# A change to a kernel

A Trainium2 kernel in Tile. Each change is traced through the code before it is run; then its result is given, and at the end why.

## The inputs

From the reference program:

~~~python
D_MODEL = 2048
BATCH = 1
SEQ = 512
DEPTH = 1
N_META = 16
EPS = 1e-6
D_MIX = D_MODEL
GLA_WIDTH = D_MIX // 4
GLA_HEADS = 4
GLA_DV = GLA_WIDTH // GLA_HEADS
GLA_DK = GLA_DV // 2
GLA_RANK = 16
GLA_TAU = 16.0
GLA_CHUNK = 64
DIFF_WIDTH = D_MIX // 4
DIFF_HEADS = 4
DIFF_DV = DIFF_WIDTH // DIFF_HEADS
DIFF_DQK = DIFF_DV // 2
Q_BLOCK = 128
N_BUCKETS = 32
MAX_DISTANCE = 128
SSD_WIDTH = D_MIX // 2
SSD_HEADDIM = 64
SSD_HEADS = SSD_WIDTH // SSD_HEADDIM
SSD_GROUPS = 2
SSD_STATE = 128
SSD_CONV = 5
SSD_CHUNK = 128
SSD_CONV_DIM = SSD_WIDTH + 2 * SSD_GROUPS * SSD_STATE
IN_SIZES = (
    GLA_HEADS * GLA_DK, GLA_HEADS * GLA_DK, GLA_WIDTH, GLA_WIDTH, 2 * GLA_RANK,
    2 * DIFF_HEADS * DIFF_DQK, 2 * DIFF_HEADS * DIFF_DQK, DIFF_WIDTH, DIFF_WIDTH,
    SSD_WIDTH, SSD_CONV_DIM, 2 * SSD_HEADS,
)
IN_TOTAL = sum(IN_SIZES)
kernel_name = 'hybrid_gla_diffattn_ssd_encoder'
_first_inputs = setup_inputs
_narrow_inputs = setup_inputs
~~~

The reference program's inputs, by name, type and shape:

~~~text
x: float32 [1, 512, 2048]
meta_tokens: float32 [16, 2048]
rel_bias: float32 [32, 4]
final_norm_w: float32 [2048]
norm_w: float32 [1, 2048]
w_in: float32 [1, 2048, 6208]
w_out: float32 [1, 2048, 2048]
gla_wa2: float32 [1, 2, 16, 256]
gla_ba: float32 [1, 2, 256]
gla_norm_w: float32 [1, 128]
diff_lambda: float32 [1, 4, 64]
diff_norm_w: float32 [1, 128]
conv_w: float32 [1, 5, 1536]
conv_b: float32 [1, 1536]
ssd_A_log: float32 [1, 2, 16]
ssd_dt_bias: float32 [1, 2, 16]
ssd_D: float32 [1, 16]
ssd_norm_w: float32 [1, 1024]
~~~

## The kernel

This version passes the check below. Parts that the changes do not touch are left out, as marked.

~~~python
from contextlib import ExitStack
import math
import concourse.bass as bass
import concourse.tile as tile
from concourse import mybir
from concourse._compat import with_exitstack
F32 = mybir.dt.float32
F32R = mybir.dt.float32r
U32 = mybir.dt.uint32
AF = mybir.ActivationFunctionType
ALU = mybir.AluOpType
AX = mybir.AxisListType
PSUM = bass.MemoryType.PSUM
DRAM = bass.MemoryType.DRAM
P = 128
NM = 16
S = 512
L = NM + S
HA = NM + 2 * P
HB = L - HA
HL = L // 2
D = 2048
KT = D // P
EPS = 1e-6
NC = 4
C_GQ, C_GK, C_GV, C_GG, C_CODE = 0, 256, 512, 1024, 1536
C_DQ, C_DK, C_DV, C_DG = 1568, 2080, 2592, 3104
C_Z, C_X, C_B, C_C, C_DT = 3616, 4640, 5664, 5920, 6176
NTAB = 1040
LAMBDA_INIT = 0.8 - 0.6 * math.exp(-0.3 * 0)
M_ID, M_LE, M_GE, M_ONE, M_DU, M_GT, M_LT, M_LEC, M_GEC = range(9)
def mm(nc, out, lhsT, rhs, start=True, stop=True):
    nc.tensor.matmul(out, lhsT=lhsT, rhs=rhs, start=start, stop=stop)
@with_exitstack
def encoder_kernel(ctx, tc, x, meta, rel_bias, final_norm_w, norm_w, w_in, w_out, gla_wa2, gla_ba,
                   gla_norm_w, diff_lambda, diff_norm_w, conv_w, conv_b, A_log, dt_bias, ssd_D,
                   ssd_norm_w, masks, umask, onehot, pick, out):
    nc = tc.nc
    ctx.enter_context(nc.allow_low_precision(reason="operands split exactly into two float32r parts"))
    ctx.enter_context(nc.allow_non_contiguous_dma(reason="small parameter rows"))
    const = ctx.enter_context(tc.tile_pool(name="const", bufs=1))
    upool = ctx.enter_context(tc.tile_pool(name="upool", bufs=1))
    wpool = ctx.enter_context(tc.tile_pool(name="wpool", bufs=2))
    wk = ctx.enter_context(tc.tile_pool(name="wk", bufs=1))
    small = ctx.enter_context(tc.tile_pool(name="small", bufs=4))
    dram = ctx.enter_context(tc.tile_pool(name="dram", bufs=1, space=DRAM))
    ps_m = ctx.enter_context(tc.tile_pool(name="ps_m", bufs=4, space=PSUM))
    ps_b = ctx.enter_context(tc.tile_pool(name="ps_b", bufs=4, space=PSUM))
    def pm():
        return ps_m.tile([P, 512], F32, name="pm", tag="pm")
    def pb():
        return ps_b.tile([P, 512], F32, name="pb", tag="pb")
    BUFS = {"ya": 12, "o": 8, "st": 12, "ev": 4, "w": 8}
    def slot(tag, shape=None, dt=F32, name=None):
        return wk.tile(shape or [P, 532], dt, name=name or tag, tag=tag, bufs=BUFS[tag])
    def cpy(out, in_, **kw):
        nc.scalar.activation(out, in_, AF.Copy, **kw)
    tt = nc.vector.tensor_tensor
    ts_ = nc.vector.tensor_scalar
    stt = nc.vector.scalar_tensor_tensor
    gtt = nc.gpsimd.tensor_tensor
    xv = x.rearrange("b (t p) d -> (b t) p d", p=P)
    xt = {}
    def load_x(t):
        for j in range(4):
            xt[t, j] = slot("ya" if t < 2 else "o", [P, 512], name="xt")
            nc.sync.dma_start(xt[t, j], xv[t][:, j * 512:(j + 1) * 512])
    warm = const.tile([P, 1], F32, name="warm")
    nc.vector.memset(warm, 0.0)
    nc.scalar.activation(warm, warm, AF.Exp)
    zp = const.tile([P, 15, 64], F32, name="zp")
    nc.vector.memset(zp, 0.0)
    vz = [zp[:, 2 * i:2 * i + 2].rearrange("p a b -> p (a b)") for i in range(4)]
    wz = [zp[:, 8 + 2 * i:10 + 2 * i].rearrange("p a b -> p (a b)") for i in range(2)]
    kz = [zp[:, 12 + i] for i in range(2)]
    ez = [zp[:, 14, NM * i:NM * i + NM] for i in range(4)]
    XE = const.tile([96, 512], F32R, name="XE")
    BE = const.tile([96, P], F32R, name="BE")
    RB = const.tile([96, 4], F32R, name="RB")
    cpy(XE, zp[0:96, 0:8].rearrange("p a b -> p (a b)"))
    cpy(BE, vz[0][0:96])
    cpy(RB, vz[0][0:96, 0:4])
    for i in range(2):
        mt = wpool.tile([P, 1024], F32, name="mt", tag="whi" if i else "wlo")
        nc.gpsimd.memset(mt, 0.0)
        nc.sync.dma_start(mt[0:NM], meta[:, i * 1024:(i + 1) * 1024])
        for j in range(2):
            xt[4, 2 * i + j] = mt[:, j * 512:(j + 1) * 512]
    load_x(0)
    mtile = const.tile([P, 5, P], F32, name="masks")
    nc.sync.dma_start(mtile[:, M_ID], masks[M_ID])
    ident = mtile[:, M_ID, :]
    load_x(1)
    vecs = slot("st", [92, P], name="vecs")
    nc.sync.dma_start(vecs[0:16], norm_w.rearrange("o (k p) -> (o k) p", p=P))
    nc.sync.dma_start(vecs[16:76], conv_w.rearrange("o k (j p) -> (o k j) p", p=P))
    nc.sync.dma_start(vecs[76:88], conv_b.rearrange("o (j p) -> (o j) p", p=P))
    nc.sync.dma_start(vecs[88:92].rearrange("h (z k) -> h z k", z=2),
                        gla_ba.rearrange("o z (h k) -> (o h) z k", h=4))
    mhalf = const.tile([P, 8], F32, name="mhalf")
    nc.gpsimd.memset(mhalf, -0.5)
    def rstd(ss, n, cols, rows=P):
        v = small.tile([P, 8], F32, name="rs_v", tag="rs_v")
        r = small.tile([P, 8], F32, name="rs_r", tag="rs_r")
        ts_(v[0:rows, 0:cols], ss, 1.0 / n, EPS, ALU.mult, ALU.add)
        gtt(r[0:rows, 0:cols], v[0:rows, 0:cols], mhalf[0:rows, 0:cols], ALU.pow)
        return r
    def wtile(shape, dt, name, tag):
        if tag is None:
            return wpool.tile(shape, dt, name=name, tag=name)
        return slot(tag, shape, dt, name=name)
    def wsplit(parts, shape, raw_tag=None, tag=None):
        raw = wtile(shape, F32, "wraw", raw_tag)
        for dst, src in parts(raw):
            nc.sync.dma_start(dst, src)
        hi = wtile(shape, F32R, "whi", tag)
        lo = wtile(shape, F32R, "wlo", tag)
        with tc.high_priority():
            cpy(hi, raw)
            tt(lo, raw, hi.bitcast(F32), ALU.subtract)
        return hi, lo
    win = w_in.rearrange("o (k p) c -> p (o k) c", p=P)
    wout = w_out.rearrange("o (k p) c -> p (o k) c", p=P)
    def t1_weights(c0, nk, tag):
        out_ = []
        for k0 in range(0, KT, 8):
            raw = wpool.tile([P, 8, P], F32, name="wraw")
            nc.sync.dma_start(raw, win[:, k0:k0 + 8, c0:c0 + P])
            for i in range(0, 8, nk):
                hi = slot(tag, [P, nk, P], F32R, name="whi")
                lo = slot(tag, [P, nk, P], F32R, name="wlo")
                cpy(hi, raw[:, i:i + nk])
                tt(lo, raw[:, i:i + nk], hi.bitcast(F32), ALU.subtract)
                out_.append((hi, lo))
        return out_
    def t1_half(acc, ws, hf):
        nk = KT // len(ws)
        o, us = (acc[0][:, 0:HA], slice(0, HA)) if hf == 0 else (acc[1][:, 0:HB], slice(HA, L))
        for k in range(KT):
            hi, lo = ws[k // nk]
            for n, (wt, ur) in enumerate(((hi, uh[k]), (hi, ul[k]), (lo, uh[k]))):
                mm(nc, o, wt[:, k % nk, :], ur[:, us], k == 0 and n == 0, k == KT - 1 and n == 2)
    def t1(cols, tokens=True):
        acc = (pm(), pm()) if tokens else (pm(),)
        for kc in range(2):
            ks = slice(kc * 8, kc * 8 + 8)
            c0 = cols[0][0]
            hi, lo = wsplit(lambda raw: [(raw, win[:, ks, c0:c0 + P])], [P, 8, P])
            for kk in range(8):
                k = kc * 8 + kk
                for n, (wt, ur) in enumerate(((hi, uh[k]), (hi, ul[k]), (lo, uh[k]))):
                    first = k == 0 and n == 0
                    last = k == KT - 1 and n == 2
                    if tokens:
                        mm(nc, acc[0][:, 0:HA], wt[:, kk, :], ur[:, 0:HA], first, last)
                        mm(nc, acc[1][:, 0:HB], wt[:, kk, :], ur[:, HA:L], first, last)
                    else:
                        mm(nc, acc[0], wt[:, kk, :], ur[:, NM:L], first, last)
        return acc if tokens else acc[0]
    def take(dst, acc, rows=slice(0, P), **kw):
        cpy(dst[rows, 0:HA], acc[0][rows, 0:HA], **kw)
        cpy(dst[rows, HA:L], acc[1][rows, 0:HB], **kw)
    def t2(src, c0, ah, al, off, order=tuple(range(KT)), nk=2):
        acc = [pm() for _ in range(NC)]
        for n in range(0, KT, nk):
            k0 = order[n]
            hi, lo = wsplit(lambda raw: [(raw, src[:, k0:k0 + nk, c0:c0 + 512])], [P, nk, 512])
            for t in range(NC):
                ts = slice(off + t * P, off + (t + 1) * P)
                for kk in range(nk):
                    k = k0 + kk
                    first = n == 0 and kk == 0
                    last = n == KT - nk and kk == nk - 1
                    mm(nc, acc[t], ah[k][:, ts], hi[:, kk, :], first, False)
                    mm(nc, acc[t], ah[k][:, ts], lo[:, kk, :], False, False)
                    mm(nc, acc[t], al[k][:, ts], hi[:, kk, :], False, last)
        return acc
    def v4(ap):
        return ap.rearrange("p (a b) -> p a b", a=4)
    uh = [upool.tile([P, L], F32R, name=f"uh{k}", tag=f"uh{k}") for k in range(KT)]
    ul = [upool.tile([P, L], F32R, name=f"ul{k}", tag=f"ul{k}") for k in range(KT)]
    b_w = t1_weights(C_B, 4, "st")
    comb_w = []
    for k0 in (0, 8):
        raw = slot("ev", [P, 8, 64], name="wraw")
        for i, c0 in enumerate((C_CODE, C_DT)):
            nc.sync.dma_start(raw[:, :, 32 * i:32 * i + 32], win[:, k0:k0 + 8, c0:c0 + 32])
        w_ = wpool.tile([P, 8, P], F32R, name="whi")
        cpy(w_[:, :, 0:64], raw)
        tt(w_[:, :, 64:P], raw, w_[:, :, 0:64].bitcast(F32), ALU.subtract)
        comb_w.append(w_)
    load_x(2)
    load_x(3)
    def comb_half(acc, hf):
        o, us = (acc[0][:, 0:HA], slice(0, HA)) if hf == 0 else (acc[1][:, 0:HB], slice(HA, L))
        for k in range(KT):
            for n, ur in enumerate((uh[k], ul[k])):
                mm(nc, o, comb_w[k // 8][:, k % 8, :], ur[:, us], k == 0 and n == 0, k == KT - 1 and n == 1)
    vt = const.tile([P, 92], F32, name="vt")
    pv = pb()
    nc.tensor.transpose(pv[:, 0:92], vecs, ident[0:92, 0:92])
    nc.vector.tensor_copy(vt, pv[:, 0:92])
    nw = vt[:, 0:16]
    gba = vt[:, 88:92]
    def normalize(t):
        rows = NM if t == 4 else P
        ss = small.tile([P, 1], F32, name="ss")
        ssq = small.tile([P, 5], F32, name="ssq", bufs=5)
        nc.gpsimd.memset(ssq[:, 4:5], EPS)
        for j in range(4):
            scr = slot("w")
            if j < (2 if t < 2 else 3):
                nc.scalar.activation(scr[0:rows, 0:512], xt[t, j][0:rows], AF.Square, scale=D ** -0.5,
                                     accum_out=ssq[0:rows, j:j + 1])
            else:
                nc.vector.tensor_tensor_reduce(scr[0:rows, 0:512], xt[t, j][0:rows], xt[t, j][0:rows], 1.0 / D, 0.0,
                                               ALU.mult, ALU.add, ssq[0:rows, j:j + 1])
        nc.vector.tensor_reduce(ss[0:rows], ssq[0:rows], AX.X, ALU.add)
        r = small.tile([P, 1], F32, name="r")
        gtt(r[0:rows], ss[0:rows], mhalf[0:rows, 0:1], ALU.pow)
        for j in range(4):
            if j == 3:
                cpy(xt[t, j][0:rows], xt[t, j][0:rows], scale=r[0:rows, 0:1])
            else:
                ts_(xt[t, j][0:rows], xt[t, j][0:rows], r[0:rows, 0:1], None, ALU.mult)
    def features(parts, us):
        for k in range(KT):
            pt = pb()
            n = 0
            for t in parts:
                nc.tensor.transpose(pt[:, n:n + P], xt[t, k // 4][:, (k % 4) * P:(k % 4 + 1) * P], ident)
                n += NM if t == 4 else P
            cpy(uh[k][:, us], pt[:, 0:n], scale=nw[:, k:k + 1])
            stt(ul[k][:, us], pt[:, 0:n], nw[:, k:k + 1], uh[k][:, us].bitcast(F32), ALU.mult, ALU.subtract)
    for t in (4, 0, 1):
        normalize(t)
    features((4, 0, 1), slice(0, HA))
    comb_ps, b_ps = (pm(), pm()), (pm(), pm())
    t1_half(b_ps, b_w, 0)
    comb_half(comb_ps, 0)
    for t in (2, 3):
        normalize(t)
    features((2, 3), slice(HA, L))
    t1_half(b_ps, b_w, 1)
    comb_half(comb_ps, 1)
    ut = const.tile([P, P], U32, name="umask")
    nc.sync.dma_start(ut, umask)
    row32 = const.tile([P, 80], F32, name="row32")
    nc.sync.dma_start(row32[:, 0:32], dt_bias.rearrange("o z h -> o (z h)").broadcast_to([P, 32]))
    nc.sync.dma_start(row32[:, 32:64], A_log.rearrange("o z h -> o (z h)").broadcast_to([P, 32]))
    nc.sync.dma_start(row32[:, 64:80], ssd_D.broadcast_to([P, 16]))
    gn = const.tile([P, 2, P], F32, name="gn")
    nc.sync.dma_start(gn[:, 0], gla_norm_w.broadcast_to([P, P]))
    nc.sync.dma_start(gn[:, 1], diff_norm_w.broadcast_to([P, P]))
    ts_(gn[:, 0], gn[:, 0], 0.5, None, ALU.mult)
    ts_(gn[:, 1], gn[:, 1], 1.0 - LAMBDA_INIT, 0.5, ALU.mult, ALU.mult)
    nc.sync.dma_start(mtile[:, 1:5], masks[1:5].rearrange("m p q -> p m q"))
    mstr = slot("w", [P, 4, P], name="mstr")
    nc.sync.dma_start(mstr, masks[5:9].rearrange("m p q -> p m q"))
    pks = slot("w", [P, 32], name="pks")
    nc.sync.dma_start(pks, pick.rearrange("p z h -> p (z h)"))
    pkr = const.tile([P, 32], F32R, name="pkr")
    cpy(pkr, pks)
    cwx = const.tile([P, 5, 8], F32, name="cwx")
    cwb = const.tile([P, 5, 4], F32, name="cwb")
    cvv = vt[:, 16:76].rearrange("p (k j) -> p k j", j=12)
    cbb = const.tile([P, 12], F32, name="cbb")
    ts_(cwx, cvv[:, :, 0:8], 0.25, None, ALU.mult)
    ts_(cwb, cvv[:, :, 8:12], 0.5, None, ALU.mult)
    ts_(cbb[:, 0:8], vt[:, 76:84], 0.25, None, ALU.mult)
    ts_(cbb[:, 8:12], vt[:, 84:88], 0.5, None, ALU.mult)
    comb = const.tile([P, L], F32, name="comb")
    nc.gpsimd.memset(comb[64:P], 0.0)
    for acc, us, n in ((comb_ps[0], slice(0, HA), HA), (comb_ps[1], slice(HA, L), HB)):
        cpy(comb[0:64, us], acc[64:P, 0:n])
        tt(comb[0:64, us], acc[0:64, 0:n], comb[0:64, us], ALU.add)
    ptd = pb()
    for c in range(NC):
        nc.tensor.transpose(ptd[:, c * P:(c + 1) * P], comb[:, NM + c * P:NM + (c + 1) * P], ident)
    ptm = pb()
    nc.tensor.transpose(ptm[0:NM, 0:P], comb[:, 0:NM], ident)
    CS = const.tile([96, L], F32R, name="CS")
    cpy(CS[0:32], comb[0:32])
    cpy(CS[64:96], comb[0:32])
    tt(CS[32:64], comb[0:32], CS[0:32].bitcast(F32), ALU.subtract)
    dts = slot("w", [P, 3, 5, 32], name="dts")
    dtx, sp_e, sp_u = dts[:, 0], dts[:, 1], dts[:, 2]
    nc.gpsimd.memset(dtx, 0.0)
    tt(dtx[:, 0:4], v4(ptd)[:, :, 32:64], row32[:, None, 0:32].broadcast_to([P, 4, 32]), ALU.add)
    tt(dtx[0:NM, 4], ptm[0:NM, 32:64], row32[0:NM, 0:32], ALU.add)
    sp_l = slot("w", [P, 5, 32], name="sp_l")
    dtt = const.tile([P, 5, 32], F32, name="dtt")
    nc.scalar.activation(sp_e, dtx, AF.Abs)
    nc.scalar.activation(sp_e, sp_e, AF.Exp, scale=-1.0)
    ts_(sp_u, sp_e, 1.0, None, ALU.add)
    nc.scalar.activation(sp_l, sp_u, AF.Ln)
    stt(sp_e, sp_u, -1.0, sp_e, ALU.add, ALU.subtract)
    nc.scalar.activation(sp_u, sp_l, AF.Exp, scale=-1.0)
    tt(sp_e, sp_e, sp_u, ALU.mult)
    tt(sp_l, sp_l, sp_e, ALU.subtract)
    stt(dtt, dtx, 0.0, sp_l, ALU.max, ALU.add)
    ea = const.tile([P, 32], F32, name="ea")
    nc.scalar.activation(ea, row32[:, 32:64], AF.Exp)
    at = const.tile([P, 5, 32], F32, name="at")
    stt(at, dtt, -1.0, ea[:, None, :].broadcast_to([P, 5, 32]), ALU.mult, ALU.mult)
    pd = pb()
    for j, (m, z) in enumerate(((M_GT, 0), (M_LE, 0), (M_LT, 1), (M_GE, 1), (M_ONE, 0), (M_ONE, 1))):
        mm(nc, pd[:, j * 64:(j + 1) * 64], mstr[:, m - M_GT] if m >= M_GT else mtile[:, m, :],
           at[:, 0:4, z * 16:z * 16 + 16])
    mm(nc, pd[0:NM, 384:400], mstr[0:NM, 0, 0:NM], at[0:NM, 4, 0:16])
    dec = const.tile([P, 6, 4, 16], F32, name="dec")
    nc.scalar.activation(dec.rearrange("p a b c -> p (a b c)"), pd[:, 0:384], AF.Exp)
    Xs = const.tile([P, 2, 4, 16], F32, name="Xs")
    px = pb()
    for z in range(2):
        mm(nc, px[:, z * 64:(z + 1) * 64], mstr[:, 2 + z], at[:, 0:4, z * 16:z * 16 + 16])
    ts_(Xs[:, 0].rearrange("p c h -> p (c h)"), px[:, 0:64], -1.0, None, ALU.mult)
    nc.vector.tensor_copy(Xs[:, 1].rearrange("p c h -> p (c h)"), px[:, 64:128])
    Xr = slot("w", [P, S], F32R, name="Xr")
    for z in range(2):
        px = pb()
        for c in range(NC):
            mm(nc, px[0:32, c * P:(c + 1) * P], at[:, c, :], mstr[:, 2 + z])
        zs = slice(32 * z, 32 * z + 32)
        cpy(Xr[zs], px[0:32])
        tt(Xr[64 + 32 * z:96 + 32 * z], px[0:32], Xr[zs].bitcast(F32), ALU.subtract)
    xem = const.tile([NM, 16], F32, name="xem")
    nc.scalar.activation(xem, pd[0:NM, 384:400], AF.Exp)
    tt(xem, xem, dtt[0:NM, 4, 0:16], ALU.mult)
    xef = const.tile([P, 2, 4, 16], F32, name="xef")
    tt(xef[:, 0], dtt[:, 0:4, 0:16], dec[:, 0], ALU.mult)
    tt(xef[:, 1], dtt[:, 0:4, 16:32], dec[:, 2], ALU.mult)
    dtd = const.tile([P, 4, 16], F32, name="dtd")
    tt(dtd, dtt[:, 0:4, 0:16], dtt[:, 0:4, 16:32], ALU.subtract)
    def conv_tile(j, tag, cps=None):
# ... lines 336 to 342 left out
        acc = slot(tag, [P, L], name="acc")
# ... lines 344 to 347 left out
        nc.scalar.activation(th, acc, AF.Tanh, scale=2.0 if j < 8 else 1.0)
        stt(acc, th, 1.0, acc, ALU.add, ALU.mult)
        return acc
    def hb(ap):
        return ap[:, :, None].broadcast_to([ap.shape[0], ap.shape[1], 64])
    def h3(ap):
        return ap.rearrange("p (h d) -> p h d", d=64)
    def bc(ap):
        return ap[:, :, None].broadcast_to([P, 4, P])
    scd = const.tile([P, 2, NC], F32, name="scd")
    dfac = const.tile([P, NC, 16], F32, name="dfac")
    yacc = {}
    def ssd_decay(g):
# ... lines 361 to 378 left out
        return em
    def halves(src, hi, lo):
        cpy(hi, src)
        tt(lo, src, hi.bitcast(F32), ALU.subtract)
    def mm3(out, a, b):
        mm(nc, out, a[0], b[0], True, False)
        mm(nc, out, a[0], b[1], False, False)
        mm(nc, out, a[1], b[0], False, True)
    def ssd_group(g, em):
        BT = conv_tile(8 + g, "st", b_ps if g == 0 else None)
        CT = conv_tile(10 + g, "st")
# ... lines 390 to 392 left out
        def cs(c):
            return slice(0, NM) if c == 4 else slice(NM + c * P, NM + (c + 1) * P)
        Bt = [slot("st", [P, 4, P], F32R, name="Bt") for _ in range(2)]
        pt = pb()
# ... lines 397 to 401 left out
        pt = pb()
# ... lines 403 to 407 left out
        pt = pb()
# ... lines 409 to 411 left out
        for c in range(NC):
            junk = small.tile([P, P], F32, name="junk", bufs=2)
# ... lines 414 to 446 left out
        def yoff(z, c, S0):
            p_ = pb()
            Ss = [slot("w", [P, 512], F32R, name="Ss") for _ in range(2)]
            halves(S0, *Ss)
            mm3(p_, [c_[:, cs(c)] for c_ in CTs], Ss)
            t_ = slot("w", [P, 512], name="yo")
            tt(h3(t_), h3(p_), hb(dec[:, 1 + 2 * z, c, G8]), ALU.mult)
            gtt(yacc[g, c], yacc[g, c], t_, ALU.add)
# ... lines 455 to 480 left out
        pt = pb()
# ... lines 482 to 485 left out
        pt = pb()
# ... lines 487 to 489 left out
    WA = const.tile([96, 4, P], F32R, name="WA")
# ... lines 491 to 498 left out
    F, B = slice(0, 64), slice(64, 128)
    og = [slot("o", [P, 512], name="og") for _ in range(NC)]
    def flat(tl):
        return tl.rearrange("p c t -> p (c t)")
    def decays(h, reset):
        t_ = slot("w", [P, L], name="gt")
        G = slot("w", [P, L], name="G")
        for hf in range(2):
# ... lines 507 to 511 left out
        nc.scalar.activation(t_, t_, AF.Exp, scale=-1.0)
        nc.scalar.activation(t_, t_, AF.Ln, bias=1.0)
        X = slot("w", [P, L], name="X")
# ... lines 515 to 517 left out
        tot = small.tile([P, 4], F32, name="tot", tag="tot")
        mid = small.tile([P, 4], F32, name="mid", tag="mid")
        sin = small.tile([P, 4], F32, name="sin", tag="sin")
        gdec = small.tile([P, 4], F32, name="gdec", tag="gdec")
        zr = small.tile([P, 4], F32, name="zr", tag="zr")
# ... lines 523 to 528 left out
        nc.scalar.activation(sin, sin, AF.Exp, scale=1.0 / 16)
        nc.scalar.activation(gdec, tot, AF.Exp, scale=1.0 / 16)
        nc.vector.tensor_copy(zr[F], tot[F])
        nc.gpsimd.memset(zr[B], 0.0)
        E = [slot("st", [P, 4, P], name=f"E{i}") for i in range(3)]
# ... lines 534 to 540 left out
        nc.scalar.activation(Em, Em, AF.Exp, scale=1.0 / 16)
        return E, Em, sin, gdec
    def gla_decays(p):
        reset = slot("w", [P, L], name="reset")
        nc.gpsimd.memset(reset, 1.0)
        nc.gpsimd.memset(reset[:, 0:1], 0.0)
        for c in range(NC):
            nc.gpsimd.memset(reset[:, NM + c * P:NM + c * P + 1], 0.0)
        return [decays(2 * p + i, reset) for i in range(2)]
    def gla_pair(p, dd):
# ... lines 551 to 555 left out
        cpy(qf, qps, scale=0.125)
# ... lines 557 to 576 left out
        for i in range(2):
            E = dd[i][0]
# ... lines 579 to 581 left out
            tt(flat(E[0]), flat(E[0]), qd, ALU.mult)
        after = gla_decays(1) if p == 0 else None
        for i in range(2):
            h = 2 * p + i
            E, Em, sin, gdec = dd[i]
            ko, km = kout[i]
            v, vm = tok(t1([(C_GV + h * P, P, 0)]), "ya", (NM, 0), "gv", vz[h])
            Sp = slot("w", [P, 4, P], name="Sp")
            nc.gpsimd.memset(Sp[B, 3], 0.0)
            pt = pb()
            mm(nc, pt[0:64, 0:P], km, vm)
            nc.vector.tensor_copy(Sp[F, 0], pt[0:64, 0:P])
            pc = pb()
            for c in range(4):
                mm(nc, pc[:, c * P:(c + 1) * P], ko[:, c], v[:, c])
            for c in range(3):
                stt(Sp[F, c + 1], Sp[F, c], gdec[F, c:c + 1], pc[F, c * P:(c + 1) * P], ALU.mult, ALU.add)
            for c in (3, 2, 1):
                stt(Sp[B, c - 1], Sp[B, c], gdec[B, c:c + 1], pc[B, c * P:(c + 1) * P], ALU.mult, ALU.add)
            tt(Sp, Sp, bc(sin), ALU.mult)
            pf_, pk_ = pb(), pb()
            H0, H1 = slice(0, 64), slice(64, 128)
            for c in range(4):
                pf, pk = pf_[:, c * P:(c + 1) * P], pk_[:, c * P:(c + 1) * P]
                for out_, z, m, n in ((pf, F, H0, H1), (pf, F, H1, H1), (pk, B, H0, H0), (pk, B, H1, H0),
                                      (pf, F, H0, H0), (pk, B, H1, H1)):
                    mm(nc, out_[m, n], E[1][z, c, m], E[0][z, c, n])
            A = slot("w", [P, 4, P], name="A")
            tt(A[H0], v4(pf_[H0]), mtile[H0, None, M_DU, :].broadcast_to([64, 4, P]), ALU.mult)
            tt(A[H1, :, H1], v4(pf_[H1])[:, :, H1], mtile[H1, None, M_DU, H1].broadcast_to([64, 4, 64]), ALU.mult)
            cpy(A[H1, :, H0], v4(pk_[H1])[:, :, H0])
            for hh in (H0, H1):
                nc.vector.copy_predicated(A[hh, :, hh], ut[hh, None, hh].broadcast_to([64, 4, 64]),
                                          v4(pk_[hh])[:, :, hh])
            po = pb()
# ... lines 617 to 619 left out
            ss = small.tile([P, 4], F32, name="ssd4")
            for c in range(4):
                junk = small.tile([P, P], F32, name="junk", bufs=2)
                nc.scalar.activation(junk, po[:, c * P:(c + 1) * P], AF.Square, accum_out=ss[:, c:c + 1])
            r = rstd(ss, P, 4)
            for c in range(4):
                ts_(og[c][:, h * P:(h + 1) * P], po[:, c * P:(c + 1) * P], r[:, c:c + 1], None, ALU.mult)
        return after
    dd = gla_decays(0)
    def silu2(g):
        th = slot("ev", [P, 512], name="th")
        nc.scalar.activation(th, g, AF.Tanh, scale=0.5)
        stt(th, th, 1.0, g, ALU.add, ALU.mult)
        return th
    for g in range(2):
        snw = slot("st", [P, 512], name="snw")
        nc.gpsimd.dma_start(snw, ssd_norm_w[:, g * 512:(g + 1) * 512].broadcast_to([P, 512]))
        acc = t2(win, C_Z + g * 512, uh, ul, NM)
        for c in range(NC):
            s_ = silu2(acc[c])
            y = yacc[g, c]
            tt(y, y, s_, ALU.mult)
            ss = small.tile([P, 1], F32, name="ss")
            nc.scalar.activation(s_, y, AF.Square, accum_out=ss)
            r = rstd(ss, 512, 1)
            stt(y, y, r[:, 0:1], snw, ALU.mult, ALU.mult)
    gla_pair(1, gla_pair(0, dd))
    rb = small.tile([32, 4], F32, name="rb")
    nc.gpsimd.dma_start(rb, rel_bias)
    cpy(RB[0:32], rb)
    tt(RB[32:64], rb, RB[0:32].bitcast(F32), ALU.subtract)
    tabd = dram.tile([4, NTAB], F32, name="tabd")
    for i in range(0, NTAB, 512):
        n = min(512, NTAB - i)
        oh = slot("w", [96, 512], name="oh")
        nc.gpsimd.dma_start(oh[:, 0:n], onehot[:, i:i + n])
        ohr = slot("w", [96, 512], F32R, name="ohr")
        cpy(ohr[:, 0:n], oh[:, 0:n])
        p_ = pb()
        mm(nc, p_[0:4, 0:n], RB, ohr[:, 0:n])
        tb = slot("w", [4, 512], name="tb")
        nc.vector.tensor_copy(tb[:, 0:n], p_[0:4, 0:n])
        nc.gpsimd.dma_start(tabd[:, i:i + n], tb[:, 0:n])
    tabr = dram.tile([4, P, NTAB], F32, name="tabr")
    for h in range(4):
        nc.gpsimd.dma_start(tabr[h], tabd[h:h + 1, :].broadcast_to([P, NTAB]))
    lp = slot("w", [P, 4, 64], name="lp")
    nc.gpsimd.dma_start(lp.rearrange("p a b -> p (a b)"),
                        diff_lambda.rearrange("o a b -> o (a b)").broadcast_to([P, 256]))
    ls = const.tile([P, 4], F32, name="ls")
    for i in range(2):
        tt(lp[:, 2 * i], lp[:, 2 * i], lp[:, 2 * i + 1], ALU.mult)
        nc.vector.tensor_reduce(ls[:, i:i + 1], lp[:, 2 * i], AX.X, ALU.add)
    nc.scalar.activation(ls[:, 0:2], ls[:, 0:2], AF.Exp)
    stt(ls[:, 2:3], ls[:, 1:2], -LAMBDA_INIT, ls[:, 0:1], ALU.add, ALU.subtract)
    nlam = ls[:, 2:3]
    vd = [tok(t1([(C_DV + h * P, P, 0)]), "ya", (0, 512), "vd", vz[h]) for h in range(4)]
    od = [slot("ya", [P, 512], name="od") for _ in range(NC)]
    def attention(h):
        bt = wk.tile([P, 912], F32, name="bt", tag="bt", bufs=1)
        r0 = tabr[h, 0:1, 0:1]
        nc.gpsimd.dma_start(bt, bass.AP(tensor=r0.tensor, offset=r0.offset + 127, ap=[[NTAB - 1, P], [1, 912]]))
        kps = t1([(C_DK + h * P, P, 0)])
        kh = [slot("st", [P, L], F32R, name="kh") for _ in range(2)]
        kl = [slot("st", [P, L], F32R, name="kl") for _ in range(2)]
        AB = [(slice(64 * i, 64 * i + 64), slice(64 - 64 * i, 128 - 64 * i)) for i in range(2)]
        for i, (a, b) in enumerate(AB):
            for ps, us, n in ((kps[0], slice(0, HA), HA), (kps[1], slice(HA, L), HB)):
                for r_ in (a, b):
                    cpy(kh[i][r_, us], ps[a, 0:n])
                    tt(kl[i][r_, us], ps[a, 0:n], kh[i][a, us].bitcast(F32), ALU.subtract)
        qps = t1([(C_DQ + h * P, P, 0)], tokens=False)
        qs = [slot("st", [P, S], F32R, name="qs") for _ in range(2)]
        for i, (a, b) in enumerate(AB):
            cpy(qs[i][a], qps[a], scale=0.125)
            stt(qs[i][b], qps[a], 0.125, qs[i][a].bitcast(F32), ALU.mult, ALU.subtract)
        return bt, kh, kl, qs
    def softmax(h, b, src):
        bt, kh, kl, qs = src
        bs = slice(b * P, (b + 1) * P)
        sm = small.tile([P, 8], F32, name="sm")
        pr = []
        for i in range(2):
            p = slot("w", [P, L], name="p")
            for hf in range(2):
                hs = slice(hf * HL, (hf + 1) * HL)
                ps = pb()
                mm(nc, ps[:, 0:HL], qs[i][:, bs], kh[i][:, hs], True, False)
                mm(nc, ps[:, 0:HL], qs[i][:, bs], kl[i][:, hs], False, True)
                b0 = P * (3 - b) + hf * HL
                nc.vector.tensor_tensor_reduce(p[:, hs], ps[:, 0:HL], bt[:, b0:b0 + HL], 1.0, -3.0e38,
                                               ALU.add, ALU.max, sm[:, 2 * hf + i:2 * hf + i + 1])
            pr.append(p)
        tt(sm[:, 4:6], sm[:, 0:2], sm[:, 2:4], ALU.max)
        ts_(sm[:, 4:6], sm[:, 4:6], -1.0, None, ALU.mult)
        for i in range(2):
            nc.scalar.activation(pr[i], pr[i], AF.Exp, bias=sm[:, 4 + i:5 + i], accum_out=sm[:, 6 + i:7 + i])
        rr = small.tile([P, 4], F32, name="rr")
# ... lines 718 to 721 left out
    def values(h, b, w_, rr):
        v, vm = vd[h]
        pt = pb()
# ... lines 725 to 735 left out
        junk = small.tile([P, P], F32, name="junk", bufs=2)
        ss = small.tile([P, 1], F32, name="ss")
# ... lines 738 to 752 left out
        acc = t2(win, col, uh, ul, NM)
# ... lines 754 to 758 left out
    for k in korder:
        pt = pb()
# ... lines 761 to 763 left out
        mh[k] = upool.tile([P, S], F32R, name=f"mh{k}", tag=f"uh{k}")
        ml[k] = upool.tile([P, S], F32R, name=f"ml{k}", tag=f"ul{k}")
# ... lines 766 to 775 left out
    hss = const.tile([P, 4, 5], F32, name="hss")
    nc.gpsimd.memset(hss[:, :, 3], EPS)
    ov = out.rearrange("(t p) d -> t p d", p=P)
    def residual(t, b, acc):
        tt(hx[t, b], acc, hx[t, b], ALU.add)
        junk = slot("ev", [P, 512], name="junk")
        nc.scalar.activation(junk, hx[t, b], AF.Square, scale=D ** -0.5, accum_out=hss[:, t, b:b + 1])
    def out_products(o, t, k, hi, lo, first, last):
        ts = slice(t * P, (t + 1) * P)
        mm(nc, o, mh[k][:, ts], hi, first, False)
        mm(nc, o, mh[k][:, ts], lo, False, False)
        mm(nc, o, ml[k][:, ts], hi, False, last)
    for b in range(3):
        acc = t2(wout, b * 512, mh, ml, 0, korder)
# ... lines 790 to 793 left out
    acc = [pm() for _ in range(NC)]
# ... lines 795 to 797 left out
        k0 = korder[n]
# ... lines 799 to 811 left out
    for t in range(NC):
        for k, hi, lo in kept:
            out_products(acc[t], t, k, hi, lo, False, k == korder[-1])
        with tc.high_priority():
            tt(hx[t, 3], acc[t], hx[t, 3], ALU.add)
            junk = slot("ev", [P, 512], name="junk")
            ss = small.tile([P, 1], F32, name="ss")
            nc.vector.tensor_tensor_reduce(junk, hx[t, 3], hx[t, 3], 1.0 / D, hss[:, t, 4:5], ALU.mult, ALU.add, ss)
            r = small.tile([P, 1], F32, name="r")
# ... lines 821 to 827 left out
_INS = ['x', 'meta_tokens', 'rel_bias', 'final_norm_w', 'norm_w', 'w_in', 'w_out', 'gla_wa2', 'gla_ba',
# ... lines 829 to 834 left out
    masks = np.stack([r == c, r <= c, r >= c, r + c >= 0, r + c >= 0, r > c, r < c,
                      (r <= c) * 1.0 - (r < 64), (r >= c) * 1.0 - (r >= 64)]).astype(np.float32)
    masks[M_DU] = 1.0 + np.eye(P, dtype=np.float32)
# ... lines 838 to 846 left out
    pick = np.zeros((P, 2, 16), np.float32)
# ... lines 848 to 851 left out
def build(arrays):
    import concourse.bacc as bacc
    nc = bacc.Bacc("TRN2", target_bir_lowering=False, num_devices=1, dynamic_dma_scratch_size=8192)
    args = [nc.dram_tensor(k, v.shape, mybir.dt.from_np(v.dtype), kind="ExternalInput").ap()
            for k, v in arrays.items()]
    args.append(nc.dram_tensor("out_0_dram", (S, D), F32, kind="ExternalOutput").ap())
    with tile.TileContext(nc, schedule_with_timeline_sim=True) as tc:
        encoder_kernel(tc, *args)
    return nc
def kernel(**inputs):
    import numpy as np
    from concourse.bass_utils import run_bass_kernel_spmd
    arrays = {f"in_{k}_dram": np.ascontiguousarray(inputs[k]) for k in _INS}
    arrays.update({f"in_{k}_dram": v for k, v in _consts().items()})
    nc = build(arrays)
    r = run_bass_kernel_spmd(nc, [arrays], core_ids=[0])
    return r.results[0]["out_0_dram"].reshape(1, S, D)
~~~

## The check

Each version is built for the chip and then run in the instruction-level simulator with its race detector on. The run must end, and the outputs must be finite and agree with the reference within bounds. A version can fail by a data race, a semaphore race, a deadlock, NaN or inf, wrong values, a read of memory that it has not written, or a refusal by the build. The simulator fills memory that was never written with NaN and refuses most reads of bytes that still belong to an earlier tile. Tile gives a tile its slot at its first write; tiles of one tag take their slots in the order in which the code first writes them, while other ready work may be reordered; a deadlock over slots is found when the kernel is built. The race detector takes semaphore waits and drains, with what follows from them, as order. Queue order serves between TensorE's matmuls and transposes, except in the row-tile case below; on another engine it does not order a compute instruction's write after an earlier compute instruction's read, whatever the distance. It also counts as data races, when nothing orders them, two engines on one PSUM bank and 32-partition quadrant, reads included; two matmuls from different row tiles of one tiling mode into one bank and quadrant; and two Pool instructions in which different Q7 cores both read or both write the same 16 partitions, the cores being counted from each operand's start partition. A wait on an engine's compute instruction covers its earlier compute instructions. Most reads of SBUF or PSUM bytes last written under another tensor's name are refused, padding included.

## Change 1, to the kernel above

~~~diff
--- before.py
+++ after.py
@@ -61,15 +61,7 @@
     gtt = nc.gpsimd.tensor_tensor
     xv = x.rearrange("b (t p) d -> (b t) p d", p=P)
     xt = {}
-    def load_x(t):
-        for j in range(4):
-            xt[t, j] = slot("ya" if t < 2 else "o", [P, 512], name="xt")
-            nc.sync.dma_start(xt[t, j], xv[t][:, j * 512:(j + 1) * 512])
-    warm = const.tile([P, 1], F32, name="warm")
-    nc.vector.memset(warm, 0.0)
-    nc.scalar.activation(warm, warm, AF.Exp)
     zp = const.tile([P, 15, 64], F32, name="zp")
-    nc.vector.memset(zp, 0.0)
     vz = [zp[:, 2 * i:2 * i + 2].rearrange("p a b -> p (a b)") for i in range(4)]
     wz = [zp[:, 8 + 2 * i:10 + 2 * i].rearrange("p a b -> p (a b)") for i in range(2)]
     kz = [zp[:, 12 + i] for i in range(2)]
@@ -77,28 +69,7 @@
     XE = const.tile([96, 512], F32R, name="XE")
     BE = const.tile([96, P], F32R, name="BE")
     RB = const.tile([96, 4], F32R, name="RB")
-    cpy(XE, zp[0:96, 0:8].rearrange("p a b -> p (a b)"))
-    cpy(BE, vz[0][0:96])
-    cpy(RB, vz[0][0:96, 0:4])
-    for i in range(2):
-        mt = wpool.tile([P, 1024], F32, name="mt", tag="whi" if i else "wlo")
-        nc.gpsimd.memset(mt, 0.0)
-        nc.sync.dma_start(mt[0:NM], meta[:, i * 1024:(i + 1) * 1024])
-        for j in range(2):
-            xt[4, 2 * i + j] = mt[:, j * 512:(j + 1) * 512]
-    load_x(0)
-    mtile = const.tile([P, 5, P], F32, name="masks")
-    nc.sync.dma_start(mtile[:, M_ID], masks[M_ID])
-    ident = mtile[:, M_ID, :]
-    load_x(1)
-    vecs = slot("st", [92, P], name="vecs")
-    nc.sync.dma_start(vecs[0:16], norm_w.rearrange("o (k p) -> (o k) p", p=P))
-    nc.sync.dma_start(vecs[16:76], conv_w.rearrange("o k (j p) -> (o k j) p", p=P))
-    nc.sync.dma_start(vecs[76:88], conv_b.rearrange("o (j p) -> (o j) p", p=P))
-    nc.sync.dma_start(vecs[88:92].rearrange("h (z k) -> h z k", z=2),
-                        gla_ba.rearrange("o z (h k) -> (o h) z k", h=4))
     mhalf = const.tile([P, 8], F32, name="mhalf")
-    nc.gpsimd.memset(mhalf, -0.5)
     def rstd(ss, n, cols, rows=P):
         v = small.tile([P, 8], F32, name="rs_v", tag="rs_v")
         r = small.tile([P, 8], F32, name="rs_r", tag="rs_r")
@@ -121,25 +92,6 @@
         return hi, lo
     win = w_in.rearrange("o (k p) c -> p (o k) c", p=P)
     wout = w_out.rearrange("o (k p) c -> p (o k) c", p=P)
-    def t1_weights(c0, nk, tag):
-        out_ = []
-        for k0 in range(0, KT, 8):
-            raw = wpool.tile([P, 8, P], F32, name="wraw")
-            nc.sync.dma_start(raw, win[:, k0:k0 + 8, c0:c0 + P])
-            for i in range(0, 8, nk):
-                hi = slot(tag, [P, nk, P], F32R, name="whi")
-                lo = slot(tag, [P, nk, P], F32R, name="wlo")
-                cpy(hi, raw[:, i:i + nk])
-                tt(lo, raw[:, i:i + nk], hi.bitcast(F32), ALU.subtract)
-                out_.append((hi, lo))
-        return out_
-    def t1_half(acc, ws, hf):
-        nk = KT // len(ws)
-        o, us = (acc[0][:, 0:HA], slice(0, HA)) if hf == 0 else (acc[1][:, 0:HB], slice(HA, L))
-        for k in range(KT):
-            hi, lo = ws[k // nk]
-            for n, (wt, ur) in enumerate(((hi, uh[k]), (hi, ul[k]), (lo, uh[k]))):
-                mm(nc, o, wt[:, k % nk, :], ur[:, us], k == 0 and n == 0, k == KT - 1 and n == 2)
     def t1(cols, tokens=True):
         acc = (pm(), pm()) if tokens else (pm(),)
         for kc in range(2):
@@ -179,88 +131,198 @@
         return ap.rearrange("p (a b) -> p a b", a=4)
     uh = [upool.tile([P, L], F32R, name=f"uh{k}", tag=f"uh{k}") for k in range(KT)]
     ul = [upool.tile([P, L], F32R, name=f"ul{k}", tag=f"ul{k}") for k in range(KT)]
-    b_w = t1_weights(C_B, 4, "st")
-    comb_w = []
-    for k0 in (0, 8):
+    mtile = const.tile([P, 5, P], F32, name="masks")
+    ident = mtile[:, M_ID, :]
+    vt = const.tile([P, 92], F32, name="vt")
+    nw = vt[:, 0:16]
+    gba = vt[:, 88:92]
+    warm = const.tile([P, 1], F32, name="warm")
+    pkr = const.tile([P, 32], F32R, name="pkr")
+    ssq, rx = {}, {}
+    def load_x(t):
+        for j in range(4):
+            xt[t, j] = slot("ya" if t < 2 else "o", [P, 512], name="xt")
+            nc.sync.dma_start(xt[t, j], xv[t][:, j * 512:(j + 1) * 512])
+    def square(t, j, eng):
+        rows = NM if t == 4 else P
+        scr = slot("w")
+        if eng == "A":
+            nc.scalar.activation(scr[0:rows, 0:512], xt[t, j][0:rows], AF.Square, scale=D ** -0.5,
+                                 accum_out=ssq[t][0:rows, j:j + 1])
+        else:
+            nc.vector.tensor_tensor_reduce(scr[0:rows, 0:512], xt[t, j][0:rows], xt[t, j][0:rows], 1.0 / D, 0.0,
+                                           ALU.mult, ALU.add, ssq[t][0:rows, j:j + 1])
+    def root(t):
+        rows = NM if t == 4 else P
+        ss = small.tile([P, 1], F32, name="ss")
+        nc.vector.tensor_reduce(ss[0:rows], ssq[t][0:rows], AX.X, ALU.add)
+        rx[t] = small.tile([P, 1], F32, name="r")
+        gtt(rx[t][0:rows], ss[0:rows], mhalf[0:rows, 0:1], ALU.pow)
+    def scale(t, j, eng):
+        rows = NM if t == 4 else P
+        ap = xt[t, j][0:rows]
+        if eng == "A":
+            cpy(ap, ap, scale=rx[t][0:rows, 0:1])
+        else:
+            (nc.vector if eng == "V" else nc.gpsimd).tensor_scalar(ap, ap, rx[t][0:rows, 0:1], None, ALU.mult)
+    b_raw, b_w, comb_raw, comb_w = [], [], [], []
+    def load_b():
+        raw = wpool.tile([P, 8, P], F32, name="wraw")
+        k0 = 8 * len(b_raw)
+        nc.sync.dma_start(raw, win[:, k0:k0 + 8, C_B:C_B + P])
+        b_raw.append(raw)
+    def split_b():
+        n = len(b_w)
+        raw = b_raw[n // 2][:, 4 * (n % 2):4 * (n % 2) + 4]
+        hi = slot("st", [P, 4, P], F32R, name="whi")
+        lo = slot("st", [P, 4, P], F32R, name="wlo")
+        cpy(hi, raw)
+        tt(lo, raw, hi.bitcast(F32), ALU.subtract)
+        b_w.append((hi, lo))
+    def load_comb():
         raw = slot("ev", [P, 8, 64], name="wraw")
+        k0 = 8 * len(comb_raw)
         for i, c0 in enumerate((C_CODE, C_DT)):
-            nc.sync.dma_start(raw[:, :, 32 * i:32 * i + 32], win[:, k0:k0 + 8, c0:c0 + 32])
+            nc.scalar.dma_start(raw[:, :, 32 * i:32 * i + 32], win[:, k0:k0 + 8, c0:c0 + 32])
+        comb_raw.append(raw)
+    def split_comb():
+        raw = comb_raw[len(comb_w)]
         w_ = wpool.tile([P, 8, P], F32R, name="whi")
         cpy(w_[:, :, 0:64], raw)
         tt(w_[:, :, 64:P], raw, w_[:, :, 0:64].bitcast(F32), ALU.subtract)
         comb_w.append(w_)
-    load_x(2)
-    load_x(3)
-    def comb_half(acc, hf):
-        o, us = (acc[0][:, 0:HA], slice(0, HA)) if hf == 0 else (acc[1][:, 0:HB], slice(HA, L))
+    comb_ps, b_ps = (pm(), pm()), (pm(), pm())
+    US = (slice(0, HA), slice(HA, L))
+    BL = ((4, 0, 1), (2, 3))
+    pts = {}
+    def turn(hf, k, parts):
+        if (hf, k) not in pts:
+            pts[hf, k] = pb()
+        n = 0
+        for t in BL[hf]:
+            if t in parts:
+                nc.tensor.transpose(pts[hf, k][:, n:n + P], xt[t, k // 4][:, (k % 4) * P:(k % 4 + 1) * P], ident)
+            n += NM if t == 4 else P
+    def parts_of_u(hf, k):
+        us, n = US[hf], (HA, HB)[hf]
+        pt = pts[hf, k]
+        cpy(uh[k][:, us], pt[:, 0:n], scale=nw[:, k:k + 1])
+        stt(ul[k][:, us], pt[:, 0:n], nw[:, k:k + 1], uh[k][:, us].bitcast(F32), ALU.mult, ALU.subtract)
+    def prod_b(hf, k):
+        o = b_ps[hf][:, 0:(HA, HB)[hf]]
+        hi, lo = b_w[k // 4]
+        for n, (wt, ur) in enumerate(((hi, uh[k]), (hi, ul[k]), (lo, uh[k]))):
+            mm(nc, o, wt[:, k % 4, :], ur[:, US[hf]], k == 0 and n == 0, k == KT - 1 and n == 2)
+    def prod_comb(hf, k):
+        o = comb_ps[hf][:, 0:(HA, HB)[hf]]
+        for n, ur in enumerate((uh[k], ul[k])):
+            mm(nc, o, comb_w[k // 8][:, k % 8, :], ur[:, US[hf]], k == 0 and n == 0, k == KT - 1 and n == 1)
+    vecs = slot("st", [92, P], name="vecs")
+    pks = slot("w", [P, 32], name="pks")
+    with tc.manual_schedule():
+        load_x(0)
+        nc.scalar.dma_start(ident, masks[M_ID])
+        nc.scalar.dma_start(vecs[0:16], norm_w.rearrange("o (k p) -> (o k) p", p=P))
+        nc.scalar.dma_start(vecs[16:76], conv_w.rearrange("o k (j p) -> (o k j) p", p=P))
+        nc.scalar.dma_start(vecs[76:88], conv_b.rearrange("o (j p) -> (o j) p", p=P))
+        nc.scalar.dma_start(vecs[88:92].rearrange("h (z k) -> h z k", z=2),
+                            gla_ba.rearrange("o z (h k) -> (o h) z k", h=4))
+        nc.vector.memset(zp, 0.0)
+        for i in range(2):
+            mt = wpool.tile([P, 1024], F32, name="mt", tag="whi" if i else "wlo")
+            nc.gpsimd.memset(mt, 0.0)
+            nc.scalar.dma_start(mt[0:NM], meta[:, i * 1024:(i + 1) * 1024])
+            for j in range(2):
+                xt[4, 2 * i + j] = mt[:, j * 512:(j + 1) * 512]
+        nc.gpsimd.memset(mhalf, -0.5)
+        nc.vector.memset(warm, 0.0)
+        nc.scalar.activation(warm, warm, AF.Exp)
+        load_x(1)
+        for t in range(5):
+            ssq[t] = small.tile([P, 5], F32, name="ssq", bufs=5)
+            nc.gpsimd.memset(ssq[t][:, 4:5], EPS)
+        load_b()
+        load_x(2)
+        load_b()
+        load_x(3)
+        cpy(XE, zp[0:96, 0:8].rearrange("p a b -> p (a b)"))
+        cpy(BE, vz[0][0:96])
+        cpy(RB, vz[0][0:96, 0:4])
+        square(0, 0, "A")
+        square(0, 2, "V")
+        square(0, 1, "A")
+        square(0, 3, "V")
+        root(0)
+        load_comb()
+        load_comb()
+        nc.scalar.dma_start(pks, pick.rearrange("p z h -> p (z h)"))
+        pv = pb()
+        nc.tensor.transpose(pv[:, 0:92], vecs, ident[0:92, 0:92])
+        square(4, 0, "A")
+        square(4, 2, "V")
+        square(4, 1, "A")
+        square(4, 3, "V")
+        root(4)
+        nc.vector.tensor_copy(vt, pv[:, 0:92])
+        scale(0, 0, "V")
+        scale(0, 1, "A")
+        scale(0, 2, "V")
+        for j in range(4):
+            scale(4, j, "P")
+        LEAD = 3
+        for k in range(LEAD):
+            turn(0, k, (4, 0))
+        square(1, 0, "A")
+        square(1, 2, "V")
+        square(1, 1, "A")
+        square(1, 3, "V")
+        root(1)
+        scale(0, 3, "A")
+        split_b()
+        scale(1, 0, "V")
+        scale(1, 1, "A")
+        for k in range(LEAD):
+            turn(0, k, (1,))
+        todo = [lambda: scale(1, 2, "V"), lambda: split_b(), lambda: scale(1, 3, "A"),
+                lambda: split_comb(), lambda: square(2, 0, "A"), lambda: split_b(),
+                lambda: square(2, 2, "V"), lambda: square(2, 1, "A"), lambda: square(2, 3, "V"),
+                lambda: split_b(), lambda: root(2), lambda: split_comb(),
+                lambda: [scale(2, j, "P") for j in range(4)], lambda: square(3, 0, "A"),
+                lambda: square(3, 2, "V"), lambda: square(3, 1, "A"), lambda: square(3, 3, "V"),
+                lambda: root(3), lambda: [scale(3, j, "P") for j in range(2)],
+                lambda: scale(3, 2, "V"), lambda: scale(3, 3, "A")]
+        CLAG = 6
+        for k in range(KT + CLAG):
+            if k < KT:
+                parts_of_u(0, k)
+                if k + LEAD < KT:
+                    turn(0, k + LEAD, BL[0])
+                prod_b(0, k)
+            for _ in range(2):
+                if todo:
+                    todo.pop(0)()
+            if k >= CLAG:
+                prod_comb(0, k - CLAG)
+            if k >= KT + CLAG - LEAD:
+                turn(1, k - (KT + CLAG - LEAD), BL[1])
         for k in range(KT):
-            for n, ur in enumerate((uh[k], ul[k])):
-                mm(nc, o, comb_w[k // 8][:, k % 8, :], ur[:, us], k == 0 and n == 0, k == KT - 1 and n == 1)
-    vt = const.tile([P, 92], F32, name="vt")
-    pv = pb()
-    nc.tensor.transpose(pv[:, 0:92], vecs, ident[0:92, 0:92])
-    nc.vector.tensor_copy(vt, pv[:, 0:92])
-    nw = vt[:, 0:16]
-    gba = vt[:, 88:92]
-    def normalize(t):
-        rows = NM if t == 4 else P
-        ss = small.tile([P, 1], F32, name="ss")
-        ssq = small.tile([P, 5], F32, name="ssq", bufs=5)
-        nc.gpsimd.memset(ssq[:, 4:5], EPS)
-        for j in range(4):
-            scr = slot("w")
-            if j < (2 if t < 2 else 3):
-                nc.scalar.activation(scr[0:rows, 0:512], xt[t, j][0:rows], AF.Square, scale=D ** -0.5,
-                                     accum_out=ssq[0:rows, j:j + 1])
-            else:
-                nc.vector.tensor_tensor_reduce(scr[0:rows, 0:512], xt[t, j][0:rows], xt[t, j][0:rows], 1.0 / D, 0.0,
-                                               ALU.mult, ALU.add, ssq[0:rows, j:j + 1])
-        nc.vector.tensor_reduce(ss[0:rows], ssq[0:rows], AX.X, ALU.add)
-        r = small.tile([P, 1], F32, name="r")
-        gtt(r[0:rows], ss[0:rows], mhalf[0:rows, 0:1], ALU.pow)
-        for j in range(4):
-            if j == 3:
-                cpy(xt[t, j][0:rows], xt[t, j][0:rows], scale=r[0:rows, 0:1])
-            else:
-                ts_(xt[t, j][0:rows], xt[t, j][0:rows], r[0:rows, 0:1], None, ALU.mult)
-    def features(parts, us):
-        for k in range(KT):
-            pt = pb()
-            n = 0
-            for t in parts:
-                nc.tensor.transpose(pt[:, n:n + P], xt[t, k // 4][:, (k % 4) * P:(k % 4 + 1) * P], ident)
-                n += NM if t == 4 else P
-            cpy(uh[k][:, us], pt[:, 0:n], scale=nw[:, k:k + 1])
-            stt(ul[k][:, us], pt[:, 0:n], nw[:, k:k + 1], uh[k][:, us].bitcast(F32), ALU.mult, ALU.subtract)
-    for t in (4, 0, 1):
-        normalize(t)
-    features((4, 0, 1), slice(0, HA))
-    comb_ps, b_ps = (pm(), pm()), (pm(), pm())
-    t1_half(b_ps, b_w, 0)
-    comb_half(comb_ps, 0)
-    for t in (2, 3):
-        normalize(t)
-    features((2, 3), slice(HA, L))
-    t1_half(b_ps, b_w, 1)
-    comb_half(comb_ps, 1)
+            parts_of_u(1, k)
+            if k + LEAD < KT:
+                turn(1, k + LEAD, BL[1])
+            prod_b(1, k)
+            if k >= 1:
+                prod_comb(1, k - 1)
+        prod_comb(1, KT - 1)
+    cpy(pkr, pks)
     ut = const.tile([P, P], U32, name="umask")
     nc.sync.dma_start(ut, umask)
     row32 = const.tile([P, 80], F32, name="row32")
     nc.sync.dma_start(row32[:, 0:32], dt_bias.rearrange("o z h -> o (z h)").broadcast_to([P, 32]))
     nc.sync.dma_start(row32[:, 32:64], A_log.rearrange("o z h -> o (z h)").broadcast_to([P, 32]))
     nc.sync.dma_start(row32[:, 64:80], ssd_D.broadcast_to([P, 16]))
-    gn = const.tile([P, 2, P], F32, name="gn")
-    nc.sync.dma_start(gn[:, 0], gla_norm_w.broadcast_to([P, P]))
-    nc.sync.dma_start(gn[:, 1], diff_norm_w.broadcast_to([P, P]))
-    ts_(gn[:, 0], gn[:, 0], 0.5, None, ALU.mult)
-    ts_(gn[:, 1], gn[:, 1], 1.0 - LAMBDA_INIT, 0.5, ALU.mult, ALU.mult)
     nc.sync.dma_start(mtile[:, 1:5], masks[1:5].rearrange("m p q -> p m q"))
     mstr = slot("w", [P, 4, P], name="mstr")
     nc.sync.dma_start(mstr, masks[5:9].rearrange("m p q -> p m q"))
-    pks = slot("w", [P, 32], name="pks")
-    nc.sync.dma_start(pks, pick.rearrange("p z h -> p (z h)"))
-    pkr = const.tile([P, 32], F32R, name="pkr")
-    cpy(pkr, pks)
     cwx = const.tile([P, 5, 8], F32, name="cwx")
     cwb = const.tile([P, 5, 4], F32, name="cwb")
     cvv = vt[:, 16:76].rearrange("p (k j) -> p k j", j=12)
@@ -644,6 +706,11 @@
             r = rstd(ss, 512, 1)
             stt(y, y, r[:, 0:1], snw, ALU.mult, ALU.mult)
     gla_pair(1, gla_pair(0, dd))
+    gn = const.tile([P, 2, P], F32, name="gn")
+    nc.sync.dma_start(gn[:, 0], gla_norm_w.broadcast_to([P, P]))
+    nc.sync.dma_start(gn[:, 1], diff_norm_w.broadcast_to([P, P]))
+    ts_(gn[:, 0], gn[:, 0], 0.5, None, ALU.mult)
+    ts_(gn[:, 1], gn[:, 1], 1.0 - LAMBDA_INIT, 0.5, ALU.mult, ALU.mult)
     rb = small.tile([32, 4], F32, name="rb")
     nc.gpsimd.dma_start(rb, rel_bias)
     cpy(RB[0:32], rb)
~~~

### Trace

1. Inventory, in diff order.
 - Hunk 1: `load_x`, `warm` and the `zp` memset leave the top; the tiles and views stay.
 - Hunk 2: the fills of XE, BE and RB, `mt` (wpool tags "wlo", "whi"), `vecs`, `ident` and the `mhalf` memset move later.
 - Hunk 3: `t1_weights` and `t1_half` are removed.
 - Hunk 4: the front section becomes helpers (`square`, `root`, `scale`, `load_b`, `split_b`, `load_comb`, `split_comb`, `turn`, `parts_of_u`, `prod_b`, `prod_comb`) called under `tc.manual_schedule()`. Several loads move to the scalar queue. `pks` ("w") and `pkr` move. Tags touched: "ya", "o", "st", "ev", "w", wpool "wraw"/"whi"/"wlo", small "ss"/"r"/"ssq", PSUM "pm"/"pb".
 - Hunk 5: `gn` moves to after `gla_pair`.

2. First writes of moved tiles. `zp` is memset on Vector before `cpy(XE, ...)`; `mhalf` is memset before `root(0)`; `ident` and `vecs` are loaded before the `pv` transpose; `vt` is copied before the first `parts_of_u` uses `nw`. Column 4 of `ssq[t]` is set to EPS for all five t, and columns 0 to 3 are written by the four squares before each `root`. No read precedes its writer here.

3. Small tags. "ssq" has 5 buffers for 5 tiles. "r" has 4 for five: rx[0], rx[4], rx[1], rx[2], rx[3]. The fifth needs one of the first four released; rx[0]'s last reader is `scale(0, 3, "A")`, written before the loop. That closes the tag.

4. Tag "w", 8 slots. Square tiles are never read, so each frees after its own instruction. `pks` keeps one slot until `cpy(pkr, pks)` after the block. Allocation is from a free pool, so the other seven serve the 20 squares. "st" takes `vecs` and 8 split tiles out of 12; "ev" takes 2 of 4; "ya" and "o" take 8 each. These fit.

5. Transposes per k. For half 0, n runs 0, 16, 144. The transpose of xt[4] writes columns 0:128, with zeros past column 15 thanks to the `mt` memset; t=0 then overwrites 16:144 and t=1 fills 144:272. For k = 0..2 the (4, 0) call comes first and the (1,) call later, with n still advancing through skipped tiles. All are on TensorE in that order, so the overlap ends with the right data.

6. List indices. `split_b` runs once before the loop, then at todo positions 1, 5 and 9, popped at k = 0, 2, 4. `prod_b(0, k)` needs b_w[k // 4] at k = 4, 8, 12: already appended. `prod_comb(0, 0)` runs at k = 6 and needs comb_w[0], appended at position 3, k = 1; comb_w[1] is needed at k = 14. The 21 entries end at k = 10, before `turn(1, 0, ...)` at k = 19. No index fails.

7. Tag "whi" of wpool, bufs=2. Does it hold enough? First writes in code order:
 - `mt` for i = 1, `tag="whi" if i else "wlo"`, memset before the loop;
 - comb w_ number 0, `wpool.tile([P, 8, P], F32R, name="whi")`, at todo position 3 (k = 1);
 - comb w_ number 1, at todo position 11 (k = 5).
 The w_ tile gives a name and no tag. The name is taken as the tag here, as with the other named tiles; were the tag separate, this suspicion would disappear.

8. What frees a slot for w_ number 1? w_ number 0 is read until `prod_comb(1, 7)`. `mt` number 1 is `xt[4, 2]` and `xt[4, 3]`, read by `turn(0, k, ...)` for k // 4 = 2 and 3, that is k = 8..15. So the slot of `mt` frees only after `turn(0, 15, ...)`, which the loop issues at k = 12 (`k + LEAD` = 15).

9. Order at k = 5. Written before `todo.pop`: `parts_of_u(0, 5)`, `turn(0, 8, ...)`, `prod_b(0, 5)`. Then positions 10 and 11: `root(2)` and the second `split_comb`, whose first write is `cpy(w_[:, :, 0:64], raw)` on ScalarE. That write waits for `turn(0, 15)` on TensorE.

10. Can TensorE reach `turn(0, 15)` with ScalarE stopped there? `pb` has 4 slots. After k = 5, pts 6, 7 and 8 are live; `turn(0, 9)` takes the fourth. `turn(0, 10)` needs the slot of pts[0, 6], freed by `parts_of_u(0, 6)`, which holds `cpy(uh[k][:, us], pt[...])` on ScalarE at k = 6, behind the stopped `split_comb` copy. `prod_b(0, 6)`, ahead of that turn on TensorE, also reads the uh[6] which that same copy writes.
 The cycle: ScalarE's split copy waits for TensorE's `turn(0, 15)`; TensorE waits for ScalarE's `parts_of_u(0, 6)`; that copy stands behind the split copy.

11. Does reordering break the cycle? In the earlier text the same tag sharing existed, but the scheduler could run the transposes of `mt` before the second comb split. Now the whole section sits under `tc.manual_schedule()`. Its code is not printed; the name and the hand-interleaved `todo` indicate that written order is kept per engine. The Trainium skill's PSUM page states that the ScalarE queue is strict FIFO, so once issued in that order the later copy cannot pass.

12. Remaining places. `gn` is now written after both `gla_pair` calls. The printed end of `gla_pair` scales by `r` only; uses in the left-out parts of `gla_pair` cannot be seen. `scale` on Pool reads and writes SBUF only, with an fp32 [P, 1] scalar, which is legal. DMAs from the scalar queue are ordinary ones. `comb_ps` and `b_ps` take the four "pm" slots and are read afterwards, as before.

13. Weighing. The values, indices and first writes hold. The one fault found is the slot cycle on "whi" at k = 5. It is present on every schedule that keeps the written order, and it would be met while the kernel is built. The doubts are the default tag and the exact meaning of the manual schedule. The forecast is a deadlock.

Verdict before the run: it deadlocks (chance of passing: 17 in 100).

### Result

The version deadlocked.

~~~text
DeadlockException: Deadlock detected!
Tile whi_346 (needed by I-347, InstActivation from kernel.py::57) is waiting for a slot of tag 'whi' (without tag= or offset=, a tile's tag is its name) of pool 'wpool' (bufs=2); all of that tag's slots are held by mt_144, whi_287.
Tile wraw_1026 (needed by I-1027, InstDMACopy from kernel.py::86) is waiting for a slot of tag 'wraw' (without tag= or offset=, a tile's tag is its name) of pool 'wpool' (bufs=2); all of that tag's slots are held by wraw_902, wraw_956.
If the tiles on a line above must be live at the same time, raise bufs= for their tag or give some of them another tag.
  line 933, in kernel: nc = build(arrays)
  line 925, in build: with tile.TileContext(nc, schedule_with_timeline_sim=True) as tc:
~~~

## Why change 1 failed

Another version passed the same check. Against the failing version:

~~~diff
--- before.py
+++ after.py
@@ -228,12 +228,10 @@
         nc.scalar.dma_start(vecs[88:92].rearrange("h (z k) -> h z k", z=2),
                             gla_ba.rearrange("o z (h k) -> (o h) z k", h=4))
         nc.vector.memset(zp, 0.0)
-        for i in range(2):
-            mt = wpool.tile([P, 1024], F32, name="mt", tag="whi" if i else "wlo")
-            nc.gpsimd.memset(mt, 0.0)
-            nc.scalar.dma_start(mt[0:NM], meta[:, i * 1024:(i + 1) * 1024])
-            for j in range(2):
-                xt[4, 2 * i + j] = mt[:, j * 512:(j + 1) * 512]
+        for j in range(4):
+            xt[4, j] = slot("ya", [P, 512], name="mt")
+            nc.gpsimd.memset(xt[4, j], 0.0)
+            nc.scalar.dma_start(xt[4, j][0:NM], meta[:, j * 512:(j + 1) * 512])
         nc.gpsimd.memset(mhalf, -0.5)
         nc.vector.memset(warm, 0.0)
         nc.scalar.activation(warm, warm, AF.Exp)
~~~

Tag `whi` of `wpool` has `bufs=2`. Its first writes in code order are `mt` with i = 1, then the two `w_` tiles of `split_comb`. The message says the slots are "held by mt_144, whi_287", so whi_346 is the second `w_`; its writer I-347, an InstActivation, is `cpy(w_[:, :, 0:64], raw)`.

That `mt` is `xt[4, 2]` and `xt[4, 3]`, last read by `turn(0, 15, BL[0])`, issued at k = 12. The first `w_` is read until `prod_comb(1, 7)`. The second split is the twelfth `todo` entry, popped at k = 5. The copies of `parts_of_u(0, 6)` and later stand behind it on ScalarE. They feed `prod_b(0, 6)` and free the `pb` slots that the later turns need, so `turn(0, 15, BL[0])` is never reached. That `tc.manual_schedule()` keeps written order is likely, not printed. The `wraw_1026` line is likely only the next load queued behind.

The passing kernel had the same `mt` tag, but its comb copies sat outside any manual schedule, so the transposes could go first.

The repair gives the four meta pieces `slot("ya", ...)`: 4 + 8 = 12 tiles, exactly the 12 buffers. In the front section `whi` then holds only the two `w_` tiles, which removes the cycle itself.

The deciding rule, from the message and the code: when all slots of its tag are held, a tile waits until a holder's last access, read or write, has run.

On a chip. The build stops while the instructions are being ordered, so no program exists and nothing reaches a chip.

The trace in hindsight. Steps 7 to 10 decided it, and the message confirms the holders of `whi`. Step 4's count of 8 each for "ya" and "o" is right, since `mt` was not in "ya", and the recounts of k = 5, k = 12 and `prod_comb(1, 7)` hold. The doubt on the default tag in step 7 is settled by "a tile's tag is its name". Step 11 guessed that `tc.manual_schedule()` keeps written order; the result agrees without printing it. Step 12's doubt on `gn` in left-out lines is eased: the passing version keeps that move.

Correction: step 4's count is right for the failing version, where "ya" takes t = 0, 1 and "o" takes t = 2, 3.

To carry over. When a section is put under a fixed written order, list for each pool tag the tiles in first-write order and check that the last access of the tile whose slot is reused is issued before the new tile's first write, counting tiles that borrow the tag through `tag=`.
